# A change to a kernel

A Trainium2 kernel in Tile for eight cores. Each change is traced through the code before it is run; then its result is given, and at the end why.

## The inputs

From the reference program:

~~~python
D_MODEL = 1024
BATCH = 1
SEQ = 512
DEPTH = 1
HEAD_DIM = 64
N_HEADS_MOBA = 8
N_HEADS_DSA = 8
ROT_DIM = HEAD_DIM // 4
ROPE_THETA = 500000.0
MOBA_BLOCK = 256
MOBA_TOPK = 3
MOBA_Q_CHUNK = 16
IDX_HEADS = 8
IDX_DIM = 64
DSA_TOPK_MAX = 256
DSA_Q_CHUNK = 64
N_GROUPS = 4
EXPERTS_PER_GROUP = 8
N_EXPERTS = N_GROUPS * EXPERTS_PER_GROUP
EXPERT_TOPK = 2
D_EXPERT = 512
MOE_ROWS = 256
PLE_DIM = 256
RMS_EPS = 1e-6
A_W = N_HEADS_MOBA * HEAD_DIM
B_W = N_HEADS_DSA * HEAD_DIM
IQ_W = IDX_HEADS * IDX_DIM
IN_SPLITS = (A_W, A_W, A_W, B_W, B_W, B_W, IQ_W, IDX_DIM, IDX_HEADS, D_MODEL, D_MODEL)
IN_COLS = sum(IN_SPLITS)
kernel_name = "hybrid_moba_dsa_hiermoe_ple"
_drawn_inputs = setup_float32
def setup_float32(seed: int = 0) -> dict:
    key = jax.random.key(0)
    ks = jax.random.split(key, 20)
    f32 = jnp.float32
    nrm = lambda k, shape, fan_in: jax.random.normal(k, shape, f32) * (fan_in ** -0.5)
    gain = lambda k: 1.0 + 0.05 * jax.random.normal(k, (DEPTH, D_MODEL), f32)
    return {
        "x": jax.random.normal(ks[0], (BATCH, SEQ, D_MODEL), f32),
        "p": jax.random.normal(ks[1], (DEPTH, BATCH, SEQ, PLE_DIM), f32),
        "g_attn": gain(ks[2]),
        "w_in": nrm(ks[3], (DEPTH, D_MODEL, IN_COLS), D_MODEL),
        "w_br_a": nrm(ks[4], (DEPTH, A_W, D_MODEL), A_W),
        "w_br_b": nrm(ks[5], (DEPTH, B_W, D_MODEL), B_W),
        "w_out": nrm(ks[6], (DEPTH, D_MODEL, D_MODEL), D_MODEL),
        "g_ffn": gain(ks[7]),
        "w_grp": nrm(ks[8], (DEPTH, D_MODEL, N_GROUPS), D_MODEL),
        "b_grp": 0.01 * jax.random.normal(ks[9], (DEPTH, N_GROUPS), f32),
        "w_rt": nrm(ks[10], (DEPTH, D_MODEL, N_EXPERTS), D_MODEL),
        "b_rt": 0.01 * jax.random.normal(ks[11], (DEPTH, N_EXPERTS), f32),
        "w_gate": nrm(ks[12], (DEPTH, N_EXPERTS, D_MODEL, D_EXPERT), D_MODEL),
        "w_up": nrm(ks[13], (DEPTH, N_EXPERTS, D_MODEL, D_EXPERT), D_MODEL),
        "w_down": nrm(ks[14], (DEPTH, N_EXPERTS, D_EXPERT, D_MODEL), D_EXPERT),
        "g_ple": gain(ks[15]),
        "w_ple_gate": nrm(ks[16], (DEPTH, D_MODEL, D_MODEL), D_MODEL),
        "w_ple_proj": nrm(ks[17], (DEPTH, PLE_DIM, D_MODEL), PLE_DIM),
        "g_final": 1.0 + 0.05 * jax.random.normal(ks[18], (D_MODEL,), f32),
    }
def setup_float32(seed=0):
    import zlib
    import numpy as np
    out = dict(_drawn_inputs(seed))
    spreads = {}
    factors = {'b_grp': 11.523, 'b_rt': 4.321, 'g_ple': 6.316}
    for name, (base, spread) in spreads.items():
        noise = np.random.default_rng([zlib.crc32(name.encode()), seed]).standard_normal(out[name].shape)
        drawn = base * np.exp(spread * noise) if base else spread * noise
        out[name] = __import__('jax').numpy.asarray(drawn.astype(out[name].dtype))
    for name, factor in factors.items():
        out[name] = (out[name] * factor).astype(out[name].dtype)
    return out
def setup_inputs():
    return {k: jnp.asarray(v).astype(jnp.bfloat16) for k, v in setup_float32(0).items()}
~~~

## The kernel

This version passes the check below. Parts that the changes do not touch are left out, as marked.

~~~python
from contextlib import ExitStack
import numpy as np
import ml_dtypes
import concourse.bass as bass
from concourse import mybir
F32 = mybir.dt.float32
BF = mybir.dt.bfloat16
U32 = mybir.dt.uint32
I32 = mybir.dt.int32
ALU = mybir.AluOpType
ACT = mybir.ActivationFunctionType
AX = mybir.AxisListType
ENG = mybir.EngineType
GROUPS = [list(range(8))]
ALL = ("core_a", "core_b", "hbm")
NEG = -1.0e30
FLOOR = -1.0e29
EPS = 1e-6
CAP = 64
def input_shard_spec():
    return {
        "w_gate": (None, ALL, None, None),
        "w_up": (None, ALL, None, None),
        "w_down": (None, ALL, None, None),
    }
def _constants():
    p = np.arange(128)
    ident = np.eye(128)
# ... lines 29 to 57 left out
    keyidx = (p[:, None] // 64) * 256 + np.arange(256)[None, :] - (p[:, None] % 64)
    pidtab = np.broadcast_to(64.0 * np.arange(8)[None, :], (128, 8))
    pair = (p[:, None] % 64 == p[None, :] % 64).astype(np.float64)
    swap = (p[:, None] == (p[None, :] + 64) % 128).astype(np.float64)
# ... lines 62 to 64 left out
    fparts = dict(identf=ident, keyidx=keyidx, pidtab=pidtab, pair=pair, swap=swap, half1=half1,
                  iota32=iota32, grpid=grpid)
    def pack(d, dt):
        off, o, arrs = {}, 0, []
        for k, v in d.items():
            off[k] = (o, v.shape[1])
            o += v.shape[1]
            arrs.append(np.asarray(v, dtype=np.float32))
        return np.concatenate(arrs, axis=1).astype(dt), off
    return pack(aparts, ml_dtypes.bfloat16), pack(parts, ml_dtypes.bfloat16), pack(fparts, np.float32)
def kernel(tc, ins, outs):
# ... lines 76 to 80 left out
    V, S, G, T = nc.vector, nc.scalar, nc.gpsimd, nc.tensor
    x_d = ins["x"][0]
    w_in = ins["w_in"][0]
    with tc.sbuf_pool(name="wts", bufs=1) as wp, \
            tc.sbuf_pool(name="rot", bufs=2) as rp, ExitStack() as phase, \
            tc.psum_pool(name="psx", bufs=1) as pxp, tc.psum_pool(name="ps", bufs=7) as pp:
        sb = phase.enter_context(tc.sbuf_pool(name="early", bufs=1))
        def ps(dt=F32, w=512, name="ps"):
            return pp.tile([128, w], dt, name=name, tag="ps")
        gate_on = [None]
        def load(out, in_):
            d = nc.sync.dma_start(out=out, in_=in_)
            if gate_on[0] is not None:
                tc.add_manual_dep(d.ins, gate_on[0].ins.name,
                                  mybir.DependencyInfo(mybir.DependencyClass.Sync, mybir.DependencyReason.DATA),
                                  reason="exchange first")
            return d
        def exchange(dst, src, stay=False, **pat):
            with tc.collective(replica_groups=GROUPS, shared_outs=[dst], sems=1) as cc:
                inc = cc.remote_dma_broadcast_einops(dst, src, remote_sem=cc.sems[0], **pat)
                cc.wait_inc(cc.sems[0], inc, acquire=[dst])
                trig = cc.last_trigger
            if not stay:
                gate_on[0] = trig
        def kp(ap):
            return ap.rearrange("(k p) f -> p k f", p=128)
        spid = nc.sync.partition_id()
        vpid = nc.vector.partition_id()
        ca = wp.tile([128, ca_np.shape[1]], BF, name="ca")
        load(ca[:], ca_dram[:, :])
        gbc = sb.tile([128, 1024], BF, name="gbc")
        load(gbc[:], ins["g_attn"][0:1, :].to_broadcast([128, 1024]))
        xt = [sb.tile([128, 1024], BF, name=f"xt{j}") for j in range(4)]
        for j in range(4):
            load(xt[j][:], x_d[j * 128:(j + 1) * 128, :])
        wik = sb.tile([128, 8, 2, 64], BF, name="wik")
        load(wik[:, :, 0, :], kp(w_in[:, 3584:3648]))
        wiw = sb.tile([128, 8, 8], BF, name="wiw")
        load(wiw[:], kp(w_in[:, 3648:3656]))
        cb = wp.tile([128, cb_np.shape[1]], BF, name="cb")
        load(cb[:, 0:1024], cb_dram[:, 0:1024])
        wiq = sb.tile([128, 8, 512], BF, name="wiq")
        load(wiq[:], kp(w_in[:, 3072:3584]))
        cf = wp.tile([128, cf_np.shape[1]], F32, name="cf")
        load(cf[:], cf_dram[:, :])
        grow = wp.tile([16, 128], BF, name="grow")
        load(grow[0:8, :], ins["g_ffn"][0].rearrange("(k p) -> k p", p=128))
        load(grow[8:16, :], ins["g_ple"][0].rearrange("(k p) -> k p", p=128))
        def C(n):
            if n in ca_off:
                o, w = ca_off[n]
                return ca[:, o:o + w]
            o, w = cb_off[n]
            return cb[:, o:o + w]
        def CF(n):
            o, w = cf_off[n]
            return cf[:, o:o + w]
        wq = sb.tile([128, 8, 6, 64], BF, name="wq")
# ... lines 139 to 141 left out
        wga = sb.tile([128, 8, 2, 128], BF, name="wga")
        for i in range(2):
            load(wga[:, :, i, :], kp(w_in[:, bass.ds(spid * 128 + 3656 + i * 1024, 128)]))
        xo = wp.tile([128, 512], BF, name="xo")
        for dh in range(2):
            load(xo[dh * 64:dh * 64 + 64, :], x_d[bass.ds(spid * 64, 64), dh * 512:dh * 512 + 512])
        po = sb.tile([64, 256], BF, name="po")
        load(po[:], ins["p"][0, 0][bass.ds(spid * 64, 64), :])
        wrt = wp.tile([128, 8, 36], BF, name="wrt")
        load(wrt[:, :, 0:4], kp(ins["w_grp"][0]))
        load(wrt[:, :, 4:36], kp(ins["w_rt"][0]))
        brt = wp.tile([128, 36], BF, name="brt")
        load(brt[:, 0:4], ins["b_grp"][0:1, :].to_broadcast([128, 4]))
        load(brt[:, 4:36], ins["b_rt"][0:1, :].to_broadcast([128, 32]))
        gfin = wp.tile([128, 512], BF, name="gfin")
        for dh in range(2):
            load(gfin[dh * 64:dh * 64 + 64, :],
                 ins["g_final"][dh * 512:dh * 512 + 512].unsqueeze(0).to_broadcast([64, 512]))
        wbr = sb.tile([128, 8, 1024], BF, name="wbr")
        load(wbr[0:64], ins["w_br_a"][0].rearrange("(r p) f -> p r f", p=64))
        load(wbr[64:128], ins["w_br_b"][0].rearrange("(r p) f -> p r f", p=64))
        wout = sb.tile([128, 8, 1024], BF, name="wout")
        wg, wu, wd = [None] * 4, [None] * 4, [None] * 4
        for e in range(3):
            wg[e] = wp.tile([128, 8, 512], BF, name=f"wg{e}")
            wu[e] = wp.tile([128, 8, 512], BF, name=f"wu{e}")
            wd[e] = wp.tile([128, 4, 1024], BF, name=f"wd{e}")
        def load_g(e):
            load(wg[e][:], kp(ins["w_gate"][0, e]))
        def load_u(e):
            load(wu[e][:], kp(ins["w_up"][0, e]))
        def load_d(e):
            load(wd[e][:], kp(ins["w_down"][0, e]))
        ident = C("ident")
        half_neg = wp.tile([128, 8], F32, name="half_neg")
        V.memset(half_neg[:], -0.5)
        neg1 = wp.tile([128, 1], F32, name="neg1")
        V.memset(neg1[:], -1.0)
        onesf = sb.tile([128, 128], F32, name="onesf")
        V.memset(onesf[:], 1.0)
        def rstd_of(ssq, n, name):
            ms = rp.tile([128, n], F32, name=name + "ms", tag="rms_ms")
            V.tensor_scalar(ms[:], ssq, 1.0 / 1024.0, EPS, ALU.mult, ALU.add)
            r = rp.tile([128, n], F32, name=name + "r", tag="rms_r")
            G.tensor_tensor(r[:], ms[:], half_neg[:, 0:n], ALU.pow)
            return r
        startup = tc.manual_schedule(engines={ENG.DVE, ENG.Activation, ENG.Pool, ENG.PE})
        startup.__enter__()
        hT = sb.tile([128, 8, 512], BF, name="hT")
        ssq4 = sb.tile([128, 4], F32, name="ssq4")
        def square(j):
            sq = rp.tile([128, 1024], BF, name="sq", bufs=1)
            S.activation(sq[:], xt[j][:], ACT.Square, accum_out=ssq4[:, j:j + 1])
        for j in range(4):
            xg = rp.tile([128, 1024], BF, name="xg", tag="xg")
            V.tensor_tensor(xg[:], xt[j][:], gbc[:], ALU.mult)
            if j < 2:
                square(j)
            tp = ps(BF, 1024, f"xtp{j}")
            t3 = tp[:].rearrange("p (k t) -> p k t", k=8)
            for k in range(8):
                T.transpose(tp[:, k * 128:(k + 1) * 128], xg[:, k * 128:(k + 1) * 128], ident)
            S.activation(hT[:, 0:4, j * 128:(j + 1) * 128], t3[:, 0:4], ACT.Copy)
            V.tensor_copy(hT[:, 4:8, j * 128:(j + 1) * 128], t3[:, 4:8])
        square(2)
        square(3)
        hTo = sb.tile([128, 8, 64], BF, name="hTo")
        V.tensor_copy(hTo[:], hT[:, :, bass.ds(vpid * 64, 64)])
        G.tensor_copy(wik[:, :, 1, :], wik[:, :, 0, :])
        ikp = ps(F32, 512, "ikp")
# ... lines 212 to 218 left out
        cso = sb.tile([128, 2, 64], BF, name="cso")
        V.tensor_copy(cso[:, 0, :], C("cos")[:, bass.ds(vpid * 64, 64)])
        V.tensor_copy(cso[:, 1, :], C("sin")[:, bass.ds(vpid * 64, 64)])
        ms = sb.tile([128, 4], F32, name="ms")
        rc = sb.tile([128, 4], F32, name="rc")
        V.tensor_scalar(ms[:], ssq4[:], 1.0 / 1024.0, EPS, ALU.mult, ALU.add)
        G.tensor_tensor(rc[:], ms[:], half_neg[:, 0:4], ALU.pow)
        iw = sb.tile([128, 8], F32, name="iw")
        V.tensor_copy(iw[:], iwp[:, 0:8])
        iwa = sb.tile([128, 8], F32, name="iwa")
        V.scalar_tensor_tensor(iwa[:], iw[:], -1.0, iw[:], ALU.mult, ALU.max)
        sgn = sb.tile([128, 8], F32, name="sgn")
        V.tensor_scalar(sgn[:], iw[:], 0.0, 2.0, ALU.is_ge, ALU.mult)
        V.tensor_scalar(sgn[:], sgn[:], -1.0, None, ALU.add)
        ikT = sb.tile([128, 512], BF, name="ikT")
        kzb = rp.tile([128, 512], BF, name="kzb", tag="rope_zb")
        S.activation(kzb[:], ikp[:], ACT.Copy)
        krot = ps(F32, 512, "krot")
        T.matmul(krot[:], C("perm"), kzb[:], start=True, stop=True)
        kt1 = rp.tile([128, 512], BF, name="kt1", tag="rope_t1")
        kt2 = rp.tile([128, 512], BF, name="kt2", tag="rope_t2")
        V.tensor_tensor(kt1[:], kzb[:], C("cos"), ALU.mult)
        V.tensor_tensor(kt2[:], krot[:], C("sin"), ALU.mult)
        V.tensor_tensor(ikT[:], kt1[:], kt2[:], ALU.add)
        dsg = sb.tile([128, 8, 128], BF, name="dsg", tag="gbc")
        for h in range(8):
            V.tensor_scalar(dsg[:, h, :], ident, sgn[:, h:h + 1], None, ALU.mult)
        iqp = ps(F32, 512, "iqp")
        for ct in range(4):
            for k in range(8):
                T.matmul(iqp[:, ct * 64:ct * 64 + 64], wiq[:, k, ct * 128:ct * 128 + 128], hTo[:, k, :],
                         start=(k == 0), stop=(k == 7))
        qzb = rp.tile([128, 256], BF, name="qzb", bufs=1)
        S.activation(qzb[:], iqp[:, 0:256], ACT.Copy)
        qrot = ps(F32, 512, "qrot")
        T.matmul(qrot[:, 0:256], C("perm"), qzb[:], start=True, stop=True)
        iqT = sb.tile([128, 256], BF, name="iqT")
        qt1 = rp.tile([128, 256], BF, name="qt1", bufs=1)
        qt2 = rp.tile([128, 256], BF, name="qt2", bufs=1)
        def a4(ap):
            return ap.rearrange("p (a b) -> p a b", a=4)
        V.tensor_tensor(a4(qt1[:]), a4(qzb[:]), cso[:, 0, :].unsqueeze(1).to_broadcast([128, 4, 64]), ALU.mult)
        V.tensor_tensor(a4(qt2[:]), a4(qrot[:, 0:256]), cso[:, 1, :].unsqueeze(1).to_broadcast([128, 4, 64]), ALU.mult)
        V.tensor_tensor(iqT[:], qt1[:], qt2[:], ALU.add)
        dg = sb.tile([128, 4, 128], F32, name="dg")
        for j in range(4):
            G.tensor_scalar(dg[:, j, :], CF("identf"), rc[:, j:j + 1], None, ALU.mult)
        pid64 = sb.tile([128, 1], F32, name="pid64")
        V.tensor_copy(pid64[:], CF("pidtab")[:, bass.ds(vpid, 1)])
        cm = sb.tile([128, 256], F32, name="cm")
        V.tensor_scalar(cm[:], CF("keyidx"), pid64[:, 0:1], NEG, ALU.is_gt, ALU.mult)
        rls = []
        rlt = [sb.tile([128, 2, 2, 256], BF, name=f"rlt{i}", tag=f"xt{2 * i + 1}") for i in range(2)]
        for b, hs_ in enumerate(((0, 2), (1, 3), (4, 6), (5, 7))):
            sp_ = ps(F32, 512, "sidx")
            for i, h in enumerate(hs_):
                r0 = (h % 2) * 64
                for kh in range(2):
                    T.matmul(sp_[kh * 64:kh * 64 + 64, i * 256:(i + 1) * 256],
                             iqT[r0:r0 + 64, (h // 2) * 64:(h // 2) * 64 + 64],
                             ikT[r0:r0 + 64, kh * 256:kh * 256 + 256], start=True, stop=True)
            rl = rlt[b // 2][:, b % 2]
            h = hs_[0]
            S.activation(rl[:, 0, :], sp_[:, 0:256], ACT.Relu, scale=iwa[:, h:h + 1])
            h = hs_[1]
            V.tensor_scalar(rl[:, 1, :], sp_[:, 256:512], iwa[:, h:h + 1], 0.0, ALU.mult, ALU.max)
            rls.append((hs_, rl))
        rrk = ps(F32, 512, "rrk")
        for j in range(4):
            T.matmul(rrk[(j // 2) * 64:(j // 2) * 64 + 64, (j % 2) * 128:(j % 2) * 128 + 128], onesf[:, 0:64],
                     dg[:, j, :], start=True, stop=True)
        rrks = sb.tile([128, 256], F32, name="rrks")
        S.activation(rrks[:], rrk[:, 0:256], ACT.Copy)
        scp = ps(F32, 512, "scp")
        n = 0
        for hs_, rl in rls:
            for i, h in enumerate(hs_):
                T.matmul(scp[:, 0:256], dsg[:, h, :], rl[:, i, :], start=(n == 0), stop=(n == 7))
                n += 1
        score = sb.tile([128, 256], F32, name="score")
        V.tensor_tensor(score[:], scp[:, 0:256], rrks[:], ALU.mult)
        V.tensor_tensor(score[:], score[:], cm[:], ALU.add)
        work = sb.tile([128, 256], F32, name="work")
        lst = sb.tile([128, 128], F32, name="lst")
        def rounds(lo, hi):
            for i in range(lo, hi):
                src = score if i == 0 else work
                V.max(lst[:, i * 8:i * 8 + 8], src[:])
                if i < 15:
                    V.match_replace(work[:], lst[:, i * 8:i * 8 + 8], src[:], -2.0e30)
# ... lines 309 to 312 left out
        rrow = sb.tile([128, 512], F32, name="rrow")
        S.activation(rrow[:], rowp[:], ACT.Copy)
        csr = sb.tile([128, 2, 512], BF, name="csr")
        G.tensor_tensor(csr[:, 0, :], C("cos"), rrow[:], ALU.mult)
        G.tensor_tensor(csr[:, 1, :], C("sin"), rrow[:], ALU.mult)
        qkT = sb.tile([128, 2, 512], BF, name="qkT", tag="xt2")
        qT, kT = qkT[:, 0], qkT[:, 1]
        def proj_rope(c, dst, zscale):
# ... lines 321 to 324 left out
            zb = rp.tile([128, 512], BF, name="zb", tag="rope_zb")
# ... lines 326 to 328 left out
            rb = rp.tile([128, 512], BF, name="rb")
            S.activation(rb[:], rps[:], ACT.Copy)
            t1 = rp.tile([128, 512], BF, name="t1", tag="rope_t1")
            t2 = rp.tile([128, 512], BF, name="t2", tag="rope_t2")
            G.tensor_tensor(t1[:], zb[:], csr[:, 0, :], ALU.mult)
            G.tensor_tensor(t2[:], rb[:], csr[:, 1, :], ALU.mult)
            return t1, t2, dst
        def rope_sum(r):
            t1, t2, dst = r
            sp_ = ps(F32, 512, "rsum")
            T.matmul(sp_[:], ident, t1[:], start=True, stop=False)
            T.matmul(sp_[:], ident, t2[:], start=False, stop=True)
            S.activation(dst, sp_[:], ACT.Copy)
        rk = proj_rope(1, kT, 1.0)
        rq = proj_rope(0, qT, 0.125)
        vt = sb.tile([128, 4, 128], BF, name="vt")
# ... lines 345 to 353 left out
        oT = sb.tile([128, 8, 64], BF, name="oT")
        oTf = oT[:].rearrange("p a b -> p (a b)")
        PT = sb.tile([128, 2, 4, 512], BF, name="PT", tag="wiq")
        def scores(b, j):
            r0 = b * 64
            w = (j + 1) * 128
            sp_ = ps(F32, 512, "S")
            T.matmul(sp_[:, 0:w], qT[r0:r0 + 64, j * 128:(j + 1) * 128], kT[r0:r0 + 64, 0:w],
                     start=True, stop=False, skip_group_check=True)
            if b == 0:
                T.matmul(sp_[:, w - 128:w], ident, C("tri"), start=False, stop=True, skip_group_check=True)
            return sp_
        def probs(b, j, sp_, nm):
            w = (j + 1) * 128
            P = rp.tile([128, 512], BF, name="P", bufs=4)
            sm = rp.tile([128, 1], F32, name="sm", bufs=4)
            S.activation(P[:, 0:w], sp_[:, 0:w], ACT.Exp, bias=nm[:, 0:1], accum_out=sm[:])
            return P, sm
        def outT(b, j):
            r0 = b * 64
            otp = ps(F32, 512, "otp")
            for kk in range(j + 1):
                T.matmul(otp[r0:r0 + 64, 0:128], vt[:, kk, r0:r0 + 64], PT[:, b, kk, j * 128:(j + 1) * 128],
                         start=(kk == 0), stop=(kk == j))
            S.activation(oTf[r0:r0 + 64, j * 128:(j + 1) * 128], otp[r0:r0 + 64, 0:128], ACT.Copy)
        JS = (3, 2, 1, 0)
        sA = {j: scores(0, j) for j in JS}
        pA = {}
        for j in JS:
            w = (j + 1) * 128
            nm = rp.tile([128, 1], F32, name="nm", bufs=4)
            V.tensor_reduce(nm[:], sA[j][:, 0:w], AX.X, ALU.max, negate=True)
            pA[j] = probs(0, j, sA[j], nm)
        rounds(13, 16)
        gat = sb.tile([128, 8, 2, 64], BF, name="gat", tag="xt0")
        gps_ = []
        for i in range(2):
            gp = ps(F32, 512, "gp")
            for k in range(8):
                T.matmul(gp[:], wga[:, k, i, :], hT[:, k, :], start=(k == 0), stop=(k == 7))
            gth = rp.tile([128, 512], F32, name="gth", tag="xg")
            S.activation(gth[:], gp[:], ACT.Copy)
            gps_.append(gth)
        for j in JS:
            w = (j + 1) * 128
            P, sm = pA[j]
            rs = rp.tile([128, 1], F32, name="rs", bufs=4)
            G.tensor_tensor(rs[:], sm[:], neg1[:], ALU.pow)
            S.activation(P[:, 0:w], P[:, 0:w], ACT.Copy, scale=rs[:, 0:1])
            tp = ps(BF, 1024, "ptp")
            for kk in range(j + 1):
                T.transpose(tp[:, kk * 128:(kk + 1) * 128], P[:, kk * 128:(kk + 1) * 128], ident)
            S.activation(PT[:, 0, 0:j + 1, j * 128:(j + 1) * 128],
                         tp[:, 0:w].rearrange("p (k q) -> p k q", q=128), ACT.Copy)
        for j in JS:
            outT(0, j)
        for i in range(2):
            gth = gps_[i]
            G.tensor_tensor(gth[:], gth[:], rrow[:], ALU.mult)
            S.activation(gth[:], gth[:], ACT.Tanh, scale=0.5)
            G.tensor_scalar(gat[:, :, i, :], gth[:].rearrange("p (a b) -> p a b", b=64), 0.5, 0.5, ALU.mult, ALU.add)
        gts = sb.tile([128, 8, 2, 64], BF, name="gts", tag="xt1")
        exchange(gts[:].rearrange("p r i f -> p r (i f)"), gat[:].rearrange("p r i f -> p r (i f)"), stay=True,
                 rearrange="R p S f -> S p R f")
        ppt = ps(BF, 1024, "ppt")
        for k in range(2):
            T.transpose(ppt[:, k * 64:k * 64 + 64], po[:, k * 128:(k + 1) * 128], ident[0:64, 0:64])
        poT = wp.tile([128, 2, 64], BF, name="poT")
        S.activation(poT[:], ppt[:, 0:128].rearrange("p (a b) -> p a b", a=2), ACT.Copy)
        gtp = ps(BF, 1024, "gtp")
        T.transpose(gtp[:, 0:16], grow[:], ident[0:16, 0:16])
        gcf = wp.tile([128, 2, 8], F32, name="gcf")
        S.activation(gcf[:], gtp[:, 0:16].rearrange("p (a b) -> p a b", a=2), ACT.Copy)
        wrg = wp.tile([128, 8, 36], F32, name="wrg")
        G.tensor_tensor(wrg[:], wrt[:], gcf[:, 0, :].unsqueeze(2).to_broadcast([128, 8, 36]), ALU.mult)
        sB = {j: scores(1, j) for j in JS}
        oth = ps(F32, 512, "oth")
        T.matmul(oth[:, 0:128], CF("swap"), lst[:], start=True, stop=True)
        mins = sb.tile([128, 129], F32, name="mins")
        V.tensor_tensor(mins[:, 0:127], lst[:, 0:127], oth[:, 126::-1], ALU.min)
        V.tensor_copy(mins[:, 127:128], lst[:, 127:128])
        V.tensor_copy(mins[:, 128:129], oth[:, 127:128])
        thr = sb.tile([128, 1], F32, name="thr")
        V.tensor_reduce(thr[:], mins[:], AX.X, ALU.max)
        V.tensor_scalar(thr[:], thr[:], FLOOR, None, ALU.max)
        junk = sb.tile([128, 3, 128], F32, name="junk")
        cnt = sb.tile([128, 4], F32, name="cnt")
        V.tensor_scalar(junk[:, 0, :], lst[:], thr[:, 0:1], None, ALU.is_gt, ALU.add, accum_out=cnt[:, 0:1])
        V.tensor_scalar(junk[:, 1, :], oth[:, 0:128], thr[:, 0:1], None, ALU.is_gt, ALU.add, accum_out=cnt[:, 1:2])
        V.tensor_scalar(junk[:, 2, :], oth[:, 0:128], thr[:, 0:1], None, ALU.is_equal, ALU.add, accum_out=cnt[:, 2:3])
        V.scalar_tensor_tensor(cnt[:, 3:4], cnt[:, 2:3], CF("half1"), cnt[:, 0:1], ALU.mult, ALU.add)
        need = sb.tile([128, 1], F32, name="need")
        V.tensor_tensor(need[:], cnt[:, 3:4], cnt[:, 1:2], ALU.add)
        V.tensor_scalar(need[:], need[:], -1.0, 128.0, ALU.mult, ALU.add)
        eq = sb.tile([128, 256], F32, name="eq", tag="work")
        V.tensor_scalar(eq[:], score[:], thr[:, 0:1], None, ALU.is_equal)
        cum = sb.tile([128, 256], F32, name="cum", tag="cm")
        V.tensor_tensor_scan(cum[:], eq[:], eq[:], 0.0, ALU.add, ALU.bypass)
        V.scalar_tensor_tensor(cum[:], cum[:], need[:, 0:1], eq[:], ALU.is_le, ALU.mult)
        nsel = sb.tile([128, 256], BF, name="nsel")
        V.scalar_tensor_tensor(nsel[:], score[:], thr[:, 0:1], cum[:], ALU.is_le, ALU.subtract)
        msk = sb.tile([128, 8, 256], BF, name="msk")
        exchange(msk[:], nsel[:], repeat="R p f -> S p R f")
        load(wout[:], kp(ins["w_out"][0]))
        load_g(0)
        load_u(0)
        load_g(1)
        pB = {}
        for j in JS:
            w = (j + 1) * 128
            sp_ = sB[j]
# ... lines 465 to 473 left out
            nm = rp.tile([128, 1], F32, name="nm", bufs=4)
            V.tensor_reduce(nm[:], sp_[:, 0:w], AX.X, ALU.max, negate=True)
            pB[j] = probs(1, j, sp_, nm)
        for n_, j in enumerate(JS):
            w = (j + 1) * 128
            P, sm = pB[j]
            rs = rp.tile([128, 1], F32, name="rs", bufs=4)
            V.reciprocal(rs[:], sm[:])
            V.tensor_scalar(P[:, 0:w], P[:, 0:w], rs[:, 0:1], None, ALU.mult)
            tp = ps(BF, 1024, "ptp")
            for kk in range(j + 1):
                T.transpose(tp[:, kk * 128:(kk + 1) * 128], P[:, kk * 128:(kk + 1) * 128], ident)
            V.tensor_copy(PT[:, 1, 0:j + 1, j * 128:(j + 1) * 128],
                          tp[:, 0:w].rearrange("p (k q) -> p k q", q=128))
        for j in JS:
            outT(1, j)
        startup.__exit__(None, None, None)
        og = sb.tile([128, 8, 64], BF, name="og")
        exchange(og[:], oT[:], rearrange="R p S f -> S p R f")
        load_u(1)
        load_d(0)
        load_d(1)
        br = [ps(F32, 512, f"br{i}") for i in range(2)]
        mtab = sb.tile([128, 2, 512], BF, name="mtab", tag="xt3")
        mT = sb.tile([128, 8, 64], BF, name="mT")
        mTf = mT[:].rearrange("p a b -> p (a b)")
# ... lines 500 to 516 left out
        xacc = pxp.tile([128, 512], F32, name="xacc")
# ... lines 518 to 526 left out
        phase.close()
        sb = phase.enter_context(tc.sbuf_pool(name="late", bufs=1, reuse_waits="tile"))
        wg[3] = sb.tile([128, 8, 512], BF, name="wg3")
        wu[3] = sb.tile([128, 8, 512], BF, name="wu3")
        wd[3] = sb.tile([128, 4, 1024], BF, name="wd3")
        wproj = sb.tile([128, 2, 1024], BF, name="wproj")
        wpg = sb.tile([128, 8, 1024], BF, name="wpg")
        def norm_own(src, name):
            sq = rp.tile([128, 512], BF, name=name + "sq", tag="nsq")
            s1 = rp.tile([128, 1], F32, name=name + "s1", tag="ns1")
            S.activation(sq[:], src, ACT.Square, accum_out=s1[:])
            sp2 = ps(F32, 512, name + "s2")
            T.matmul(sp2[:, 0:1], CF("pair"), s1[:], start=True, stop=True)
            return rstd_of(sp2[:, 0:1], 1, name)
        x1Tf = sb.tile([128, 8, 64], F32, name="x1Tf", tag="x1Tf")
        for hf in range(2):
# ... lines 543 to 545 left out
            else:
                S.activation(o_, i_, ACT.Copy)
        r2 = norm_own(xacc[:], "n2")
        xn2 = sb.tile([128, 512], BF, name="xn2")
        V.tensor_scalar(xn2[:], xacc[:], r2[:, 0:1], None, ALU.mult)
        hall = sb.tile([128, 8, 512], BF, name="hall", tag="hall")
        exchange(hall[:], xn2[:], repeat="R p f -> S p R f")
        load_g(2)
        lgp = ps(F32, 512, "lgp")
        for u in range(2):
            for k in range(8):
                T.matmul(lgp[u * 64:u * 64 + 64, 0:36], x1Tf[:, k, :], wrg[:, k, :], start=(k == 0), stop=(k == 7))
        lg = sb.tile([128, 36], F32, name="lg")
        V.scalar_tensor_tensor(lg[:], lgp[:, 0:36], r2[:, 0:1], brt[:], ALU.mult, ALU.add)
        g8 = sb.tile([128, 8], F32, name="g8")
        V.memset(g8[:], NEG)
        V.tensor_copy(g8[:, 0:4], lg[:, 0:4])
        gm = sb.tile([128, 8], F32, name="gm")
        gi_ = sb.tile([128, 8], U32, name="gi_")
        V.max(gm[:], g8[:])
        V.max_index(gi_[:], gm[:], g8[:])
        ngm = sb.tile([128, 1], F32, name="ngm")
        V.tensor_scalar(ngm[:], gm[:, 0:1], -1.0, None, ALU.mult)
        eg = sb.tile([128, 4], F32, name="eg")
        es = sb.tile([128, 1], F32, name="es")
        S.activation(eg[:], lg[:, 0:4], ACT.Exp, bias=ngm[:, 0:1], accum_out=es[:])
        gif = sb.tile([128, 1], F32, name="gif")
        V.tensor_copy(gif[:], gi_[:, 0:1])
        ml = sb.tile([128, 32], F32, name="ml")
        V.tensor_scalar(ml[:], CF("grpid"), gif[:, 0:1], NEG, ALU.not_equal, ALU.mult)
        V.tensor_tensor(ml[:], ml[:], lg[:, 4:36], ALU.add)
        em = sb.tile([128, 8], F32, name="em")
        ei = sb.tile([128, 8], U32, name="ei")
        V.max(em[:], ml[:])
        V.max_index(ei[:], em[:], ml[:])
        eif = sb.tile([128, 2], F32, name="eif")
        V.tensor_copy(eif[:], ei[:, 0:2])
        dv = sb.tile([128, 1], F32, name="dv")
        V.tensor_tensor(dv[:], em[:, 1:2], em[:, 0:1], ALU.subtract)
        e2 = sb.tile([128, 1], F32, name="e2")
        S.activation(e2[:], dv[:], ACT.Exp)
        den = sb.tile([128, 1], F32, name="den")
        V.scalar_tensor_tensor(den[:], e2[:], 1.0, es[:], ALU.add, ALU.mult)
        w12 = sb.tile([128, 2], F32, name="w12")
        V.reciprocal(w12[:, 0:1], den[:])
        V.tensor_tensor(w12[:, 1:2], w12[:, 0:1], e2[:], ALU.mult)
        c1 = sb.tile([128, 32], F32, name="c1")
        V.tensor_scalar(c1[:], CF("iota32"), eif[:, 0:1], w12[:, 0:1], ALU.is_equal, ALU.mult)
        c2 = sb.tile([128, 32], F32, name="c2")
        V.tensor_scalar(c2[:], CF("iota32"), eif[:, 1:2], w12[:, 1:2], ALU.is_equal, ALU.mult)
        V.tensor_tensor(c1[:], c1[:], c2[:], ALU.add)
        cwa = sb.tile([128, 8, 32], F32, name="cwa")
        exchange(cwa[:], c1[:], repeat="R p f -> S p R f")
        load_u(2)
        load_g(3)
        load_u(3)
        load_d(2)
        load_d(3)
        load(wproj[:], kp(ins["w_ple_proj"][0]))
        load(wpg[:], kp(ins["w_ple_gate"][0]))
        cwl = sb.tile([128, 8, 4], BF, name="cwl")
        V.tensor_copy(cwl[:], cwa[:, :, bass.ds(vpid * 4, 4)])
        am = sb.tile([128, 8, 4], BF, name="am")
        V.tensor_scalar(am[:], cwl[:], 0.0, None, ALU.is_gt)
        posp = ps(F32, 512, "posp")
        p3 = posp[:, 0:32].rearrange("p (r e) -> p r e", e=4)
        T.matmul(p3, C("trilt")[0:64, :], am[0:64], start=True, stop=False, skip_group_check=True)
        for r in range(7):
            T.matmul(p3[:, r + 1:8, :], C("ones")[0:64, :], am[0:64, r, :].unsqueeze(1).to_broadcast([64, 7 - r, 4]),
                     start=False, stop=(r == 6), skip_group_check=True)
        pm = sb.tile([128, 8, 4], F32, name="pm")
        V.scalar_tensor_tensor(pm[:], p3, 1.0, am[:], ALU.add, ALU.mult)
        send = [sb.tile([128, 8, 256], BF, name=f"send{i}") for i in range(2)]
        recv = [sb.tile([128, 8, 256], BF, name=f"recv{i}") for i in range(2)]
        def moe_pass():
            Sm = sb.tile([128, 8, 4, CAP], BF, name="Sm")
            for q in range(4):
                eng = V
                eng.tensor_tensor(Sm[:, 2 * q:2 * q + 2].rearrange("p r e s -> p (r e) s"),
                                  C("iota1").unsqueeze(1).to_broadcast([128, 8, CAP]),
                                  pm[:, 2 * q:2 * q + 2].rearrange("p r e -> p (r e)").unsqueeze(2).to_broadcast([128, 8, CAP]),
                                  ALU.is_equal)
            hs = sb.tile([128, 8, 256], BF, name="hs")
# ... lines 629 to 647 left out
            CT = sb.tile([128, 2, 8, 64], BF, name="CT")
# ... lines 649 to 653 left out
            cs = sb.tile([128, 2], F32, name="cs")
            hids = [sb.tile([128, 4, 64], BF, name=f"hid{e}") for e in range(4)]
            ys = [sb.tile([128, 2, 2, 256], BF, name=f"y{pr}") for pr in range(2)]
            def gate_up(e):
                gu = ps(F32, 512, "gu")
                for i, w_ in enumerate((wg, wu)):
                    for f in range(4):
                        o = i * 256 + f * 64
                        for k in range(8):
                            T.matmul(gu[:, o:o + 64], w_[e][:, k, f * 128:(f + 1) * 128], hs[:, k, e * 64:e * 64 + 64],
                                     start=(k == 0), stop=(k == 7))
                th = rp.tile([128, 256], F32, name="th")
                S.activation(th[:], gu[:, 0:256], ACT.Tanh, scale=0.5)
                V.scalar_tensor_tensor(th[:], th[:], 1.0, gu[:, 0:256], ALU.add, ALU.mult)
                V.scalar_tensor_tensor(hids[e][:].rearrange("p a b -> p (a b)"), th[:], 0.5, gu[:, 256:512],
                                       ALU.mult, ALU.mult)
            def down(pr, ch):
                yp = ps(F32, 512, "yp")
                for f in range(4):
                    for i in range(2):
                        T.matmul(yp[i * 64:i * 64 + 64, :], hids[2 * pr + i][:, f, :],
                                 wd[2 * pr + i][:, f, :].rearrange("p (d c) -> p d c", d=2)[:, :, ch * 256:ch * 256 + 256],
                                 start=(f == 0), stop=(f == 3))
                dst = ys[pr][:, ch].rearrange("p d c -> p (d c)")
                if pr == 0:
                    V.tensor_scalar(dst, yp[:], cs[:, pr:pr + 1], None, ALU.mult)
                else:
                    S.activation(dst, yp[:], ACT.Copy, scale=cs[:, pr:pr + 1])
            def scatter(ch):
                for s2 in range(4):
                    op = ps(F32, 512, "op")
                    for u in range(2):
                        for pr in range(2):
                            for dh in range(2):
                                T.matmul(op[dh * 64:dh * 64 + 64, u * 256:u * 256 + 256], CT[:, pr, 2 * s2 + u, :],
                                         ys[pr][:, ch, dh, :], start=(pr == 0), stop=(pr == 1))
                    o2 = op[:].rearrange("p (a b) -> p a b", a=2)
                    if s2 % 2 == 0:
                        V.tensor_copy(send[ch][:, 2 * s2:2 * s2 + 2, :], o2)
                    else:
                        S.activation(send[ch][:, 2 * s2:2 * s2 + 2, :], o2, ACT.Copy)
                exchange(recv[ch][:], send[ch][:], stay=True, rearrange="R p S f -> S p R f")
            gate_up(0)
            S.activation(CT[:].rearrange("p a r t -> p (a r t)"), ctp[:], ACT.Copy)
            c3 = csp[:, 0:4].rearrange("p (a b) -> p a b", b=2)
            for i in range(2):
                V.tensor_copy(cs[i * 64:i * 64 + 64, :], c3[i * 64:i * 64 + 64, :, i])
            gate_up(1)
            gate_up(2)
            down(0, 0)
            gate_up(3)
            down(1, 0)
            scatter(0)
            down(0, 1)
            down(1, 1)
            scatter(1)
        moe_pass()
# ... lines 711 to 714 left out
                         start=(k == 0), stop=(k == 1))
        ppo = sb.tile([128, 512], F32, name="ppo")
        S.activation(ppo[:], ppj[:], ACT.Copy, scale=0.5)
        x2b = sb.tile([128, 512], BF, name="x2b")
        h3T = sb.tile([128, 8, 64], BF, name="h3T")
        gpp = ps(F32, 512, "gpp")
        s3 = sb.tile([128, 2], F32, name="s3")
        sq3 = sb.tile([128, 512], BF, name="sq3")
        s3p = ps(F32, 512, "s3p")
        gple = gcf[:, 1, :].rearrange("p (d j) -> p d j", d=2)
        for ch in range(2):
            xs = xacc[:, ch * 256:ch * 256 + 256]
            for r in range(8):
                T.matmul(xs, ident, recv[ch][:, r, :], start=False, stop=(r == 7), skip_group_check=True)
            V.tensor_copy(x2b[:, ch * 256:ch * 256 + 256], xs)
            S.activation(sq3[:, ch * 256:ch * 256 + 256], xs, ACT.Square, accum_out=s3[:, ch:ch + 1])
            ptp_ = ps(BF, 1024, "pletp")
            for j in range(2):
                T.transpose(ptp_[:, j * 128:(j + 1) * 128], x2b[:, (2 * ch + j) * 128:(2 * ch + j + 1) * 128], ident)
            V.tensor_tensor(h3T[:].rearrange("p (d j) t -> p d j t", d=2)[:, :, 2 * ch:2 * ch + 2, :],
                            ptp_[:, 0:256].rearrange("p (j d t) -> p d j t", j=2, d=2),
# ... lines 736 to 742 left out
        r3h = sb.tile([128, 1], F32, name="r3h")
        V.tensor_scalar(r3h[:], r3[:], 0.5, None, ALU.mult)
        pth = sb.tile([128, 512], F32, name="pth", tag="x1Tf")
        x3 = sb.tile([128, 512], F32, name="x3")
        s4 = sb.tile([128, 2], F32, name="s4")
        s4p = ps(F32, 512, "s4p")
        for hf in range(2):
            cs_ = slice(hf * 256, hf * 256 + 256)
            S.activation(pth[:, cs_], gpp[:, cs_], ACT.Tanh, scale=r3h[:, 0:1])
            V.scalar_tensor_tensor(x3[:, cs_], pth[:, cs_], 1.0, ppo[:, cs_], ALU.add, ALU.mult)
            V.tensor_tensor(x3[:, cs_], x3[:, cs_], xacc[:, cs_], ALU.add)
            S.activation(sq3[:, cs_], x3[:, cs_], ACT.Square, accum_out=s4[:, hf:hf + 1])
            T.matmul(s4p[:, 0:1], CF("pair"), s4[:, hf:hf + 1], start=(hf == 0), stop=(hf == 1))
        r4 = rstd_of(s4p[:, 0:1], 1, "n4")
        x3g = sb.tile([128, 512], F32, name="x3g")
        V.tensor_tensor(x3g[:], x3[:], gfin[:], ALU.mult)
        fo = sb.tile([128, 512], BF, name="fo")
        V.tensor_scalar(fo[:, 0:256], x3g[:, 0:256], r4[:, 0:1], None, ALU.mult)
        S.activation(fo[:, 256:512], x3g[:, 256:512], ACT.Copy, scale=r4[:, 0:1])
        fall = sb.tile([128, 8, 512], BF, name="fall", tag="hall")
        exchange(fall[:], fo[:], stay=True, repeat="R p f -> S p R f")
        o_d = outs[0][0].rearrange("(r t) (d f) -> d t r f", t=64, d=2)
        for dh in range(2):
            (nc.sync if dh == 0 else nc.scalar).dma_start(out=o_d[dh], in_=fall[dh * 64:dh * 64 + 64])
~~~

## The check

Each version is built for the chip and then run in the instruction-level simulator with its race detector on. The run must end, and the outputs must be finite and agree with the reference within bounds. A version can fail by a data race, a semaphore race, a deadlock, NaN or inf, wrong values, a read of memory that it has not written, or a refusal by the build. The simulator fills memory that was never written with NaN and refuses most reads of bytes that still belong to an earlier tile. Tile gives a tile its slot at its first write; tiles of one tag take their slots in the order in which the code first writes them, while other ready work may be reordered; a deadlock over slots is found when the kernel is built.

## Change 1, to the kernel above

~~~diff
--- before.py
+++ after.py
@@ -161,6 +161,7 @@
         load(wbr[0:64], ins["w_br_a"][0].rearrange("(r p) f -> p r f", p=64))
         load(wbr[64:128], ins["w_br_b"][0].rearrange("(r p) f -> p r f", p=64))
         wout = sb.tile([128, 8, 1024], BF, name="wout")
+        load(wout[:], kp(ins["w_out"][0]))
         wg, wu, wd = [None] * 4, [None] * 4, [None] * 4
         for e in range(3):
             wg[e] = wp.tile([128, 8, 512], BF, name=f"wg{e}")
@@ -172,6 +173,7 @@
             load(wu[e][:], kp(ins["w_up"][0, e]))
         def load_d(e):
             load(wd[e][:], kp(ins["w_down"][0, e]))
+        load_g(0)
         ident = C("ident")
         half_neg = wp.tile([128, 8], F32, name="half_neg")
         V.memset(half_neg[:], -0.5)
@@ -185,24 +187,34 @@
             r = rp.tile([128, n], F32, name=name + "r", tag="rms_r")
             G.tensor_tensor(r[:], ms[:], half_neg[:, 0:n], ALU.pow)
             return r
-        startup = tc.manual_schedule(engines={ENG.DVE, ENG.Activation, ENG.Pool, ENG.PE})
-        startup.__enter__()
+        manual = tc.manual_schedule(engines={ENG.DVE, ENG.Activation, ENG.Pool, ENG.PE})
+        manual.__enter__()
         hT = sb.tile([128, 8, 512], BF, name="hT")
         ssq4 = sb.tile([128, 4], F32, name="ssq4")
         def square(j):
             sq = rp.tile([128, 1024], BF, name="sq", bufs=1)
             S.activation(sq[:], xt[j][:], ACT.Square, accum_out=ssq4[:, j:j + 1])
-        for j in range(4):
-            xg = rp.tile([128, 1024], BF, name="xg", tag="xg")
-            V.tensor_tensor(xg[:], xt[j][:], gbc[:], ALU.mult)
-            if j < 2:
-                square(j)
-            tp = ps(BF, 1024, f"xtp{j}")
-            t3 = tp[:].rearrange("p (k t) -> p k t", k=8)
-            for k in range(8):
-                T.transpose(tp[:, k * 128:(k + 1) * 128], xg[:, k * 128:(k + 1) * 128], ident)
+        xgs, tps = [None] * 4, [None] * 4
+        def scale_x(j):
+            xgs[j] = rp.tile([128, 1024], BF, name="xg", tag="xg", bufs=3)
+            V.tensor_tensor(xgs[j][:], xt[j][:], gbc[:], ALU.mult)
+            tps[j] = ps(BF, 1024, f"xtp{j}")
+            for k in range(8):
+                T.transpose(tps[j][:, k * 128:(k + 1) * 128], xgs[j][:, k * 128:(k + 1) * 128], ident)
+        def evac_x(j):
+            t3 = tps[j][:].rearrange("p (k t) -> p k t", k=8)
             S.activation(hT[:, 0:4, j * 128:(j + 1) * 128], t3[:, 0:4], ACT.Copy)
             V.tensor_copy(hT[:, 4:8, j * 128:(j + 1) * 128], t3[:, 4:8])
+        scale_x(0)
+        square(0)
+        scale_x(1)
+        evac_x(0)
+        square(1)
+        scale_x(2)
+        evac_x(1)
+        scale_x(3)
+        evac_x(2)
+        evac_x(3)
         square(2)
         square(3)
         hTo = sb.tile([128, 8, 64], BF, name="hTo")
@@ -223,6 +235,13 @@
         rc = sb.tile([128, 4], F32, name="rc")
         V.tensor_scalar(ms[:], ssq4[:], 1.0 / 1024.0, EPS, ALU.mult, ALU.add)
         G.tensor_tensor(rc[:], ms[:], half_neg[:, 0:4], ALU.pow)
+        dg = sb.tile([128, 4, 128], F32, name="dg")
+        for j in range(4):
+            G.tensor_scalar(dg[:, j, :], CF("identf"), rc[:, j:j + 1], None, ALU.mult)
+        pid64 = sb.tile([128, 1], F32, name="pid64")
+        V.tensor_copy(pid64[:], CF("pidtab")[:, bass.ds(vpid, 1)])
+        cm = sb.tile([128, 256], F32, name="cm")
+        V.tensor_scalar(cm[:], CF("keyidx"), pid64[:, 0:1], NEG, ALU.is_gt, ALU.mult)
         iw = sb.tile([128, 8], F32, name="iw")
         V.tensor_copy(iw[:], iwp[:, 0:8])
         iwa = sb.tile([128, 8], F32, name="iwa")
@@ -240,9 +259,6 @@
         V.tensor_tensor(kt1[:], kzb[:], C("cos"), ALU.mult)
         V.tensor_tensor(kt2[:], krot[:], C("sin"), ALU.mult)
         V.tensor_tensor(ikT[:], kt1[:], kt2[:], ALU.add)
-        dsg = sb.tile([128, 8, 128], BF, name="dsg", tag="gbc")
-        for h in range(8):
-            V.tensor_scalar(dsg[:, h, :], ident, sgn[:, h:h + 1], None, ALU.mult)
         iqp = ps(F32, 512, "iqp")
         for ct in range(4):
             for k in range(8):
@@ -252,6 +268,10 @@
         S.activation(qzb[:], iqp[:, 0:256], ACT.Copy)
         qrot = ps(F32, 512, "qrot")
         T.matmul(qrot[:, 0:256], C("perm"), qzb[:], start=True, stop=True)
+        rrk = ps(F32, 512, "rrk")
+        for j in range(4):
+            T.matmul(rrk[(j // 2) * 64:(j // 2) * 64 + 64, (j % 2) * 128:(j % 2) * 128 + 128], onesf[:, 0:64],
+                     dg[:, j, :], start=True, stop=True)
         iqT = sb.tile([128, 256], BF, name="iqT")
         qt1 = rp.tile([128, 256], BF, name="qt1", bufs=1)
         qt2 = rp.tile([128, 256], BF, name="qt2", bufs=1)
@@ -260,13 +280,9 @@
         V.tensor_tensor(a4(qt1[:]), a4(qzb[:]), cso[:, 0, :].unsqueeze(1).to_broadcast([128, 4, 64]), ALU.mult)
         V.tensor_tensor(a4(qt2[:]), a4(qrot[:, 0:256]), cso[:, 1, :].unsqueeze(1).to_broadcast([128, 4, 64]), ALU.mult)
         V.tensor_tensor(iqT[:], qt1[:], qt2[:], ALU.add)
-        dg = sb.tile([128, 4, 128], F32, name="dg")
-        for j in range(4):
-            G.tensor_scalar(dg[:, j, :], CF("identf"), rc[:, j:j + 1], None, ALU.mult)
-        pid64 = sb.tile([128, 1], F32, name="pid64")
-        V.tensor_copy(pid64[:], CF("pidtab")[:, bass.ds(vpid, 1)])
-        cm = sb.tile([128, 256], F32, name="cm")
-        V.tensor_scalar(cm[:], CF("keyidx"), pid64[:, 0:1], NEG, ALU.is_gt, ALU.mult)
+        dsg = sb.tile([128, 8, 128], BF, name="dsg", tag="gbc")
+        for h in range(8):
+            V.tensor_scalar(dsg[:, h, :], ident, sgn[:, h:h + 1], None, ALU.mult)
         rls = []
         rlt = [sb.tile([128, 2, 2, 256], BF, name=f"rlt{i}", tag=f"xt{2 * i + 1}") for i in range(2)]
         for b, hs_ in enumerate(((0, 2), (1, 3), (4, 6), (5, 7))):
@@ -283,10 +299,6 @@
             h = hs_[1]
             V.tensor_scalar(rl[:, 1, :], sp_[:, 256:512], iwa[:, h:h + 1], 0.0, ALU.mult, ALU.max)
             rls.append((hs_, rl))
-        rrk = ps(F32, 512, "rrk")
-        for j in range(4):
-            T.matmul(rrk[(j // 2) * 64:(j // 2) * 64 + 64, (j % 2) * 128:(j % 2) * 128 + 128], onesf[:, 0:64],
-                     dg[:, j, :], start=True, stop=True)
         rrks = sb.tile([128, 256], F32, name="rrks")
         S.activation(rrks[:], rrk[:, 0:256], ACT.Copy)
         scp = ps(F32, 512, "scp")
@@ -394,12 +406,19 @@
             gth = rp.tile([128, 512], F32, name="gth", tag="xg")
             S.activation(gth[:], gp[:], ACT.Copy)
             gps_.append(gth)
+        for i in range(2):
+            gth = gps_[i]
+            G.tensor_tensor(gth[:], gth[:], rrow[:], ALU.mult)
+            S.activation(gth[:], gth[:], ACT.Tanh, scale=0.5)
+            G.tensor_scalar(gat[:, :, i, :], gth[:].rearrange("p (a b) -> p a b", b=64), 0.5, 0.5, ALU.mult, ALU.add)
+        oth = ps(F32, 512, "oth")
+        T.matmul(oth[:, 0:128], CF("swap"), lst[:], start=True, stop=True)
         for j in JS:
             w = (j + 1) * 128
             P, sm = pA[j]
             rs = rp.tile([128, 1], F32, name="rs", bufs=4)
             G.tensor_tensor(rs[:], sm[:], neg1[:], ALU.pow)
-            S.activation(P[:, 0:w], P[:, 0:w], ACT.Copy, scale=rs[:, 0:1])
+            G.tensor_scalar(P[:, 0:w], P[:, 0:w], rs[:, 0:1], None, ALU.mult)
             tp = ps(BF, 1024, "ptp")
             for kk in range(j + 1):
                 T.transpose(tp[:, kk * 128:(kk + 1) * 128], P[:, kk * 128:(kk + 1) * 128], ident)
@@ -407,11 +426,6 @@
                          tp[:, 0:w].rearrange("p (k q) -> p k q", q=128), ACT.Copy)
         for j in JS:
             outT(0, j)
-        for i in range(2):
-            gth = gps_[i]
-            G.tensor_tensor(gth[:], gth[:], rrow[:], ALU.mult)
-            S.activation(gth[:], gth[:], ACT.Tanh, scale=0.5)
-            G.tensor_scalar(gat[:, :, i, :], gth[:].rearrange("p (a b) -> p a b", b=64), 0.5, 0.5, ALU.mult, ALU.add)
         gts = sb.tile([128, 8, 2, 64], BF, name="gts", tag="xt1")
         exchange(gts[:].rearrange("p r i f -> p r (i f)"), gat[:].rearrange("p r i f -> p r (i f)"), stay=True,
                  rearrange="R p S f -> S p R f")
@@ -427,8 +441,6 @@
         wrg = wp.tile([128, 8, 36], F32, name="wrg")
         G.tensor_tensor(wrg[:], wrt[:], gcf[:, 0, :].unsqueeze(2).to_broadcast([128, 8, 36]), ALU.mult)
         sB = {j: scores(1, j) for j in JS}
-        oth = ps(F32, 512, "oth")
-        T.matmul(oth[:, 0:128], CF("swap"), lst[:], start=True, stop=True)
         mins = sb.tile([128, 129], F32, name="mins")
         V.tensor_tensor(mins[:, 0:127], lst[:, 0:127], oth[:, 126::-1], ALU.min)
         V.tensor_copy(mins[:, 127:128], lst[:, 127:128])
@@ -454,10 +466,9 @@
         V.scalar_tensor_tensor(nsel[:], score[:], thr[:, 0:1], cum[:], ALU.is_le, ALU.subtract)
         msk = sb.tile([128, 8, 256], BF, name="msk")
         exchange(msk[:], nsel[:], repeat="R p f -> S p R f")
-        load(wout[:], kp(ins["w_out"][0]))
-        load_g(0)
         load_u(0)
         load_g(1)
+        load_u(1)
         pB = {}
         for j in JS:
             w = (j + 1) * 128
@@ -487,12 +498,11 @@
                           tp[:, 0:w].rearrange("p (k q) -> p k q", q=128))
         for j in JS:
             outT(1, j)
-        startup.__exit__(None, None, None)
         og = sb.tile([128, 8, 64], BF, name="og")
         exchange(og[:], oT[:], rearrange="R p S f -> S p R f")
-        load_u(1)
         load_d(0)
         load_d(1)
+        load_g(2)
         br = [ps(F32, 512, f"br{i}") for i in range(2)]
         mtab = sb.tile([128, 2, 512], BF, name="mtab", tag="xt3")
         mT = sb.tile([128, 8, 64], BF, name="mT")
@@ -550,7 +560,7 @@
         V.tensor_scalar(xn2[:], xacc[:], r2[:, 0:1], None, ALU.mult)
         hall = sb.tile([128, 8, 512], BF, name="hall", tag="hall")
         exchange(hall[:], xn2[:], repeat="R p f -> S p R f")
-        load_g(2)
+        load_u(2)
         lgp = ps(F32, 512, "lgp")
         for u in range(2):
             for k in range(8):
@@ -596,7 +606,6 @@
         V.tensor_tensor(c1[:], c1[:], c2[:], ALU.add)
         cwa = sb.tile([128, 8, 32], F32, name="cwa")
         exchange(cwa[:], c1[:], repeat="R p f -> S p R f")
-        load_u(2)
         load_g(3)
         load_u(3)
         load_d(2)
@@ -613,7 +622,7 @@
         for r in range(7):
             T.matmul(p3[:, r + 1:8, :], C("ones")[0:64, :], am[0:64, r, :].unsqueeze(1).to_broadcast([64, 7 - r, 4]),
                      start=False, stop=(r == 6), skip_group_check=True)
-        pm = sb.tile([128, 8, 4], F32, name="pm")
+        pm = sb.tile([128, 8, 4], BF, name="pm")
         V.scalar_tensor_tensor(pm[:], p3, 1.0, am[:], ALU.add, ALU.mult)
         send = [sb.tile([128, 8, 256], BF, name=f"send{i}") for i in range(2)]
         recv = [sb.tile([128, 8, 256], BF, name=f"recv{i}") for i in range(2)]
@@ -703,8 +712,8 @@
             down(0, 0)
             gate_up(3)
             down(1, 0)
+            down(0, 1)
             scatter(0)
-            down(0, 1)
             down(1, 1)
             scatter(1)
         moe_pass()
@@ -764,3 +773,4 @@
         o_d = outs[0][0].rearrange("(r t) (d f) -> d t r f", t=64, d=2)
         for dh in range(2):
             (nc.sync if dh == 0 else nc.scalar).dma_start(out=o_d[dh], in_=fall[dh * 64:dh * 64 + 64])
+        manual.__exit__(None, None, None)
~~~

### Trace

1. The diff in order.
- `load(wout[:], ...)` and `load_g(0)` move before the first exchange; buffers `wout`, `wg[0]`.
- `startup` becomes `manual`, entered at the same place and left after the output DMAs. It fixes code order on DVE, Activation, Pool and PE.
- The x loop becomes `scale_x`/`evac_x`; tag `xg` gets `bufs=3`; PSUM tiles `xtp0..3`.
- `dg`, `pid64` and `cm` move up behind `rc`; `dsg` (tag `gbc`) moves down; `rrk` moves up behind `qrot`.
- The `gth`/`gat` block and `oth` move before the `ptp` loop of branch A; the scaling of `P` moves from Activation to Pool.
- `load_u(1)`, `load_g(2)` and `load_u(2)` move earlier.
- `pm` becomes BF, 64 bytes per partition instead of 128.
- `down(0, 1)` goes before `scatter(0)`.

2. Early loads. While `gate_on[0]` is None, `load` adds no dependency, so the two loads precede every exchange. `wout` and `wg[0]` have no tag shared with another tile. Each printed load keeps one call: `load_g(0)`, `load_u(0)`, `load_g(1)`, `load_u(1)`, `load_d(0)`, `load_d(1)`, `load_g(2)`, `load_u(2)`, then 3 and `load_d(2)`, `load_d(3)`. None is lost or doubled, so each weight is written before `gate_up` reads it. `wg[2]` and `wu[2]` lie in `wp`, which outlives both phases; no earlier tile holds their bytes.

3. The x loop, by hand. `scale_x(0)` takes xg slot 0 and one bank, then `square(0)`, `scale_x(1)` takes slot 1, `evac_x(0)`, `square(1)`, `scale_x(2)` takes slot 2, `evac_x(1)`. `scale_x(3)` is the fourth `xg` and needs slot 0. Can its release wait on something later? Its only readers are the eight transposes of j=0, earlier in PE order. At most two `xtp` tiles await evacuation: 0 and 1, 1 and 2, 2 and 3. Every `tps[j]` is filled before `evac_x(j)`; hT columns 0:128 to 384:512 are all written in both halves before `hTo` reads them. The four `square` calls fill `ssq4` columns 0 to 3 before `ms`. No cycle here.

4. Tag `xg` is later used by `gth` without `bufs`, while the pool default is 2. Shapes give max(1024*2, 512*4) = 2048 bytes, so three slots are 6144 bytes, 2048 more than before. Two `gth` tiles fit in two or in three slots, and all `xgs` are dead by then. What the builder does with different `bufs` under one tag is not printed. The space total cannot be formed because constant widths and tiles are in omitted lines; `pm` saves only 64 bytes. This remains a build risk rather than a finding.

5. `dg` at its new place reads `rc`, written by the Pool `pow` just above, and `identf` in `cf`, loaded before. Both instructions run on GpSimd: does `rc[:, j:j + 1]` cross cores? Each partition reads its own value, so a Q7 core reads what the same core wrote; Tile also tracks the dependency. `pid64` precedes `cm`, and `cum` takes tag `cm` only after `score` has read it. `rrk` reads `dg` and `onesf`, both written. `rrk` is read by `rrks` after the relus; behind it come four `sidx` banks, so 5 of the 7 slots are used, with `qrot` held only until `qt2`. `qt2` is on DVE before `dsg`, and none of its inputs waits for `sidx`. Slots suffice.

6. `dsg` now comes after `iqT`. Tag `gbc`: the last reader of `gbc` is `scale_x(3)`. `sgn` is written far above. Its reader, the `scp` matmul, is below. On DVE the later relu halves follow `dsg`, with no dependency of `dsg` on them. Closed.

7. `oth` hoisted. Does `lst` hold all 128 columns? `rounds(13, 16)` writes columns 104:128 before, in code order; the earlier rounds are partly in omitted lines but stay unchanged. `oth` then stays alive across four `ptp`, four `otp`, `ppt`, `gtp` and four `sB`. Can PE starve? With a strict rotation of 7, the seventh tile after `oth` is the third `otp`, needing the release of `oth`. The readers are `mins` and the `cnt` instructions on DVE. DVE's previous work is `rounds(13, 16)`; the moved block uses G and S only, so DVE reaches `mins` with only `lst` and `oth` as inputs and proceeds. The later reads of `oth` need `thr`, also DVE. So the bank comes free without PE moving. With a free pool, the four `sB` plus `oth` are 5 live. Both readings end without a cycle.

8. The `gth` block: Activation copies `gp`, Pool multiplies by `rrow`, Activation does Tanh, Pool writes `gat`. Activation waits for Pool in trip i, and Pool's previous work does not wait for this Tanh. `gat` (tag `xt0`) needs `scale_x(0)` and `square(0)` done. `exchange(gts, gat)` still follows both writes.

9. `G.tensor_scalar(P[:, 0:w], P[:, 0:w], rs[:, 0:1], ...)`: P is BF in SBUF and rs F32 in SBUF. The Trainium skill's GPSIMD page bars that engine from PSUM, which is not touched. Input and output are the same range, and rs comes from the preceding Pool instruction on the same partitions. `P` was written by Exp on Activation and is read by the PE transposes; Tile derives both edges. Legal.

10. `pm` in BF. Exact integers reach 256; a position of 1 to 64 is exact, and a larger count rounded to 8 bits stays above 64, so `is_equal` with `iota1` gives the same Sm. Zero stays zero. `p3` is the single PSUM input. Further uses of `pm` could lie in the omitted parts of `moe_pass`; no guess is made.

11. `down(0, 1)` before `scatter(0)` writes `ys[0][:, 1]`; `scatter(0)` reads `ys[pr][:, 0, dh, :]`. Those ranges are disjoint, and `down(1, 1)` still precedes `scatter(1)`. `hids[0]` and `hids[1]` were written by gate_up(0) and gate_up(1). `yp` is evacuated on DVE before the `op` copies, consistent with PE's order.

12. Manual order over the whole kernel. Fixed code order makes every data edge point backwards, so only slots or exchanges could close a cycle. Printed late peak: `gpp`, `s3p` and one or two `pletp` plus `ppj`, within 7. `phase.close()` now lies inside the manual region; late tiles with `reuse_waits="tile"` wait for early accessors, all earlier in code. `fall` (tag `hall`) waits for readers of `hall` in moe_pass. Exchanges were already issued inside this region (`gat`, `msk`), and every core runs one order, each trigger depending on earlier code only. Omitted lines 500 to 526 and moe_pass cannot be checked for live PSUM tiles.

13. Weighing. The riskiest new access is the long-lived `oth` bank; it is closed by DVE reaching `V.tensor_tensor(mins[:, 0:127], lst[:, 0:127], oth[:, 126::-1], ALU.min)` without needing PE again. What is left is unseen: the mixed `bufs` of `xg`, 2 KiB of SBUF, and the manual order over omitted lines. No printed line shows a failure, so a pass is expected; the next likeliest outcomes are a build refusal and a slot deadlock.

Verdict before the run: it passes the check (chance of passing: 73 in 100).

### Result

The version was refused by the build.

~~~text
AssertionError: In a pool, same tags must have the same bufs, align_bytes and offset, but bufs 2 != 3 or align_bytes 32 != 32 or offset None != None for xg
~~~

## Trying a fix

The message says that tag xg was declared in one pool with two different counts, 2 and 3; align_bytes (32) and offset (None) agree. Change 1 made the tile in scale_x ask rp for tag="xg", bufs=3. The gth tile also asks rp for tag="xg" but names no bufs, so it takes the pool's default of 2. Step 4 noted this mix but left its outcome open. While both tiles share the tag, a repair has to give both declarations one count. Setting 3 on gth keeps the deeper x pipeline and adds no slot beyond those that change 1 asked for; a separate tag would cost more space, and 2 in scale_x would undo the change. The other printed tags of rp with an explicit bufs (sq, P, sm, nm, rs, qzb, qt1, qt2) each use one count throughout.

~~~diff
--- before.py
+++ after.py
@@ -404,5 +404,5 @@
             for k in range(8):
                 T.matmul(gp[:], wga[:, k, i, :], hT[:, k, :], start=(k == 0), stop=(k == 7))
-            gth = rp.tile([128, 512], F32, name="gth", tag="xg")
+            gth = rp.tile([128, 512], F32, name="gth", tag="xg", bufs=3)
             S.activation(gth[:], gp[:], ACT.Copy)
             gps_.append(gth)
~~~

Both declarations of xg now name 3, so the refusal goes. Each slot is 2048 bytes under either shape, 6144 bytes in all, and both gth tiles reuse slots whose transposes are long past. What remains is 2 KiB more SBUF than the passing kernel, a likely use of xg or pm in left-out lines, and a slot deadlock or race under the longer manual order that the refusal hid. These risks look moderate, and a pass is likelier. Chance of passing: 77 in 100.

The patched version was refused by the build.

~~~text
ValueError: Not enough space for pool "late" with 99.28125 kb per partition, max_allocated=0 in MemoryType.SB. There was 98.1875 kb per partition left
Pool allocated at kernel.py:538
~~~

### A second try, on top of the first

The run shows the xg refusal gone and the space fault behind it: late needs 99.28125 kb and 98.1875 kb is left, 1.09375 kb short. The third xg slot costs rp 2 kb for the whole kernel; before it, 100.1875 kb would have been left, enough even with pm in F32. A repair has to free 1120 bytes while keeping three slots. In late, x3g is 512 F32 values, 2 kb, with a slot of its own. Tag x1Tf already holds x1Tf and then pth, both of that size. x3g is first written after both halves of x3, whose V.scalar_tensor_tensor calls are the last printed readers of pth, on the same engine. Giving x3g tag x1Tf brings late to 97.28125 kb and leaves weights and exchange buffers alone.

~~~diff
--- before.py
+++ after.py
@@ -764,5 +764,5 @@
             T.matmul(s4p[:, 0:1], CF("pair"), s4[:, hf:hf + 1], start=(hf == 0), stop=(hf == 1))
         r4 = rstd_of(s4p[:, 0:1], 1, "n4")
-        x3g = sb.tile([128, 512], F32, name="x3g")
+        x3g = sb.tile([128, 512], F32, name="x3g", tag="x1Tf")
         V.tensor_tensor(x3g[:], x3[:], gfin[:], ALU.mult)
         fo = sb.tile([128, 512], BF, name="fo")
~~~

The pool then fits with 0.90625 kb to spare. Tag x1Tf carries three tiles in turn, each written after the earlier one's printed readers, so neither a cycle nor an overwrite arises; x3g reads only x3 and gfin. The early pool likely fits, since the refusal names late. What remains is what the refusals hid: slots or ordering under the manual order that now spans the whole kernel, left-out lines included, and a possible left-out use of pm. Chance of passing: 79 in 100.

The patched version passed the check.

The run confirms both edits together: the declarations agree and `late` fits; it was not run on a chip. The patch cures both faults. It adds no order, since `x3g` needs `x3`, which already needs `pth`, and keeps the third slot. `ppo`, last read for `x3`, could have lent its tag instead. "spans the whole kernel" is too wide: the manual order is entered after the first loads and memsets. Left-out uses of `xg` and `pm` were guesses. The first try also said that 2 in `scale_x` "would undo the change": it would take back only the third `xg` slot. By the printed figures it would also have left 100.1875 kb for `late`, which needs 99.28125 kb, so three slots were a choice and not a need of the repair.

## Why change 1 failed

The rule comes from the first message: within one pool, tiles of one tag must agree in `bufs`, `align_bytes` and `offset`. The starting kernel was safe because neither printed `xg` site named `bufs`, so both took the default of `rp`.

The second rule is one of space: `wts` and `rot` stay open to the end, so `late` must fit in what they leave of each partition, and every separate tag of `late` adds its own slot. The smaller `xg` of the starting kernel left 2 KiB more, which covered the sum. A tag shared by tiles whose uses follow one another, such as `x1Tf`, is counted once.

On a chip. The build refuses this version, so no program exists and nothing reaches a chip.

The trace in hindsight. Step 4 is the deciding step. It found the exact pair and noted that `gth` comes "without `bufs`, while the pool default is 2", but left the outcome open as a risk. Step 13 then said "No printed line shows a failure" and forecast a pass. That sentence is false: the two printed `xg` sites are the failure. So is its phrase that "What is left is unseen: the mixed `bufs` of `xg`", because both declarations are printed. Step 4 reasoned about capacity ("Two `gth` tiles fit in two or in three slots"), which answers whether two tiles fit, not whether one tag may have two depths.

The rule that tiles of one tag share `bufs` slots implies one depth per tag. The printed code also keeps to it: `nm` and `rs` in `rp` are each created at two sites, and every one repeats `bufs=4`. Only `xg` broke that.

Step 4's byte count holds: 3 x 2048 = 6144, which is 2048 more. Its other worry was right too: that growth, less the 64 bytes of `pm`, was too much for `late`. The total could not be formed from the printed lines, so the space fault could be feared but not shown. The patched version was built and passed, which agrees with the conclusions of steps 3, 5 and 7 that no slot cycle arises.

To carry over. When a change gives a tile of a shared tag an explicit `bufs`, search the pool for every other tile of that tag and check that it declares the same number, counting the pool default where none is written. The builder compares the declared values, not whether the tiles would fit. Then count the added slots against every pool that is open at the same time or opened later.
